# A change to a kernel

A Trainium2 kernel in raw Bass. Each change is traced through the code before it is run; then its result is given, and at the end why.

## The inputs

From the reference program:

~~~python
D_MODEL = 2048
BATCH = 1
SEQ = 256
DEPTH = 1
HEAD_DIM = 64
SCALE = HEAD_DIM ** -0.5
Q_BLOCK = 128
NORM_EPS = 1e-6
NEG = -1e30
TINY = 1e-30
DIL_GROUPS = ((128, 1), (512, 4), (2048, 16))
N_DIL_GROUPS = 3
A_HEADS = 8
A_WIDTH = A_HEADS * HEAD_DIM
B_HEADS = 16
B_KV_GROUPS = 2
B_HEADS_PER_GROUP = B_HEADS // B_KV_GROUPS
CMP_LEN = 32
CMP_STRIDE = 16
CMP_HIDDEN = 256
SEL_LEN = 64
SEL_TOPK = 16
SEL_LOCAL = 2
FORCED_SCORE = 1e6
WIN = 512
B_WIDTH = B_HEADS * HEAD_DIM
C_HEADS = 8
C_VDIM = 2 * HEAD_DIM
C_WIDTH = C_HEADS * C_VDIM
N_BUCKETS = 32
BIAS_MAX_DIST = 2048
N_BIAS_A = N_DIL_GROUPS * A_HEADS
N_BIAS_HEADS = N_BIAS_A + B_HEADS + C_HEADS
D_FF = 4 * D_MODEL
N_BRANCHES = 3
IN_SPLITS = (
    3 * N_DIL_GROUPS * A_HEADS * HEAD_DIM,
    B_HEADS * HEAD_DIM,
    6 * B_KV_GROUPS * HEAD_DIM,
    3 * B_HEADS,
    C_HEADS * 2 * HEAD_DIM,
    C_HEADS * 2 * HEAD_DIM,
    C_HEADS * C_VDIM,
    N_BRANCHES * D_MODEL,
)
IN_COLS = sum(IN_SPLITS)
def setup_inputs(seed: int = 0) -> dict:
    key = jax.random.key(seed)
    ks = jax.random.split(key, 24)
    f32 = jnp.float32
    L = DEPTH
    def w(k, shape, fan_in):
        return jax.random.normal(k, shape, f32) * fan_in ** -0.5
    def gain(k, shape):
        return 1.0 + 0.02 * jax.random.normal(k, shape, f32)
    return {
        "x": jax.random.normal(ks[0], (BATCH, SEQ, D_MODEL), f32),
        "rel_bias": 0.2 * jax.random.normal(ks[1], (N_BUCKETS, N_BIAS_HEADS), f32),
        "w_in": w(ks[2], (L, D_MODEL, IN_COLS), D_MODEL),
        "cmp_k_pos": 0.2 * jax.random.normal(ks[3], (L, CMP_LEN, HEAD_DIM), f32),
        "cmp_v_pos": 0.2 * jax.random.normal(ks[4], (L, CMP_LEN, HEAD_DIM), f32),
        "cmp_k_w1": w(ks[5], (L, CMP_LEN * HEAD_DIM, CMP_HIDDEN), CMP_LEN * HEAD_DIM),
        "cmp_k_w2": w(ks[6], (L, CMP_HIDDEN, HEAD_DIM), CMP_HIDDEN),
        "cmp_v_w1": w(ks[7], (L, CMP_LEN * HEAD_DIM, CMP_HIDDEN), CMP_LEN * HEAD_DIM),
        "cmp_v_w2": w(ks[8], (L, CMP_HIDDEN, HEAD_DIM), CMP_HIDDEN),
        "diff_lambda": 0.1 * jax.random.normal(ks[9], (L, 4, HEAD_DIM), f32),
        "diff_norm": gain(ks[10], (L, C_VDIM)),
        "w_branch_a": w(ks[11], (L, A_WIDTH, D_MODEL), A_WIDTH),
        "w_branch_b": w(ks[12], (L, B_WIDTH, D_MODEL), B_WIDTH),
        "w_branch_c": w(ks[13], (L, C_WIDTH, D_MODEL), C_WIDTH),
        "w_out": w(ks[14], (L, D_MODEL, D_MODEL), D_MODEL),
        "norm_mix_pre": gain(ks[15], (L, D_MODEL)),
        "norm_mix_post": gain(ks[16], (L, D_MODEL)),
        "norm_mlp_pre": gain(ks[17], (L, D_MODEL)),
        "norm_mlp_post": gain(ks[18], (L, D_MODEL)),
        "w_up": w(ks[19], (L, D_MODEL, D_FF), D_MODEL),
        "w_down": w(ks[20], (L, D_FF, D_MODEL), D_FF),
    }
def setup_inputs(seed=0):
    import zlib
    import numpy as np
    out = dict(_drawn_inputs(seed))
    spreads = {}
    factors = {'cmp_k_pos': 78.403,
     'diff_lambda': 3.712,
     'diff_norm': 3.6,
     'norm_mix_post': 10.626,
     'norm_mlp_pre': 36.152,
     'norm_mlp_post': 60.346,
     'cmp_v_pos': 2.842}
    for name, (base, spread) in spreads.items():
        noise = np.random.default_rng([zlib.crc32(name.encode()), seed]).standard_normal(out[name].shape)
        drawn = base * np.exp(spread * noise) if base else spread * noise
        out[name] = jnp.asarray(drawn.astype(out[name].dtype))
    for name, factor in factors.items():
        out[name] = (out[name] * factor).astype(out[name].dtype)
    return out
~~~

## The kernel

This version passes the check below. Parts that the changes do not touch are left out, as marked.

~~~python
import math
from collections import namedtuple
from contextlib import ExitStack
import concourse.bass as bass
from concourse import mybir
from concourse.alu_op_type import AluOpType as ALU
F32 = mybir.dt.float32
F32R = mybir.dt.float32r
ACT = mybir.ActivationFunctionType
AX = mybir.AxisListType.X
P = 128
D = 2048
# ... lines 13 to 16 left out
W = 512
UR = 2
RING = 4
LEAD = 3
# ... lines 21 to 27 left out
A_Q, A_K, A_V = 0, 1536, 3072
# ... lines 29 to 31 left out
B_LAST = 304
CH = KC // UR
ORDER = [("qk_a", 6, CH), ("v_a", 3, CH), ("q_b", 2, CH), ("kv_b", 2, CH), ("qk_c", 4, CH), ("v_c", 2, CH),
         ("gate", 12, CH), ("branch", 4, 10), ("out", 4, CH),
         ("up0", 8, CH), ("down0", 4, 16), ("up1", 8, CH), ("down1", 4, 16)]
U0, C0 = {}, {}
_u = _c0 = 0
for _n, _c, _k in ORDER:
    U0[_n], C0[_n] = _u, _c0
# ... lines 41 to 102 left out
class Pos:
    def __init__(self, k, per=0, i=0):
        self.k, self.per, self.i = k, per, i
    def __add__(self, n):
        return Pos(self.k + n, self.per, self.i)
    def count(self, n=0):
        if isinstance(self.i, int):
            return self.k + n + self.per * self.i
        return self.i * self.per + (self.k + n)
    def loads(self):
        r = 16 * (self.k // RING + 1)
        if isinstance(self.i, int):
            return r + 16 * (self.per // RING) * self.i
        return self.i * (16 * (self.per // RING)) + r
# ... lines 117 to 119 left out
def trunk(nc, x, rel_bias, w_in, cmp_k_pos, cmp_v_pos, cmp_k_w1, cmp_k_w2, cmp_v_w1, cmp_v_w2, diff_lambda,
# ... lines 121 to 127 left out
    def sem(name):
        if name not in sems:
            sems[name] = ctx.enter_context(nc.semaphore(name))
        return sems[name]
# ... lines 132 to 175 left out
    raw = put("ring", "raw", [P, RING, UR, W])
    w_hi = put("ring", "w_hi", [P, RING, UR, W], F32R)
    w_lo = put("ring", "w_lo", [P, RING, UR, W], F32R)
# ... lines 179 to 190 left out
    x_in = put("u", "x_in", [P, 2, D], at=0)
# ... lines 192 to 235 left out
    w_in_v = w_in.rearrange("l (c p) n -> p (l c) n", p=P)
# ... lines 237 to 244 left out
    QUERIES = {"a": q_a, "b": q_b, "c": q_c}
    KEYS = {"a": k_a, "b": k_b, "c": k_c}
    def value(p, s, d):
        pr = PAIRS[p]
        if pr.kind == "a":
            col = 512 * (p % 3) + 64 * (2 * (p // 3) + d)
            return v_a[:, s, col:col + 64]
        if pr.kind == "b":
            h, br = divmod(p - NA, 2)
            return v_b[:, s, br, 64 * (h // 4):64 * (h // 4) + 64]
        return v_c[:, s, P * (p - NAB):P * (p - NAB) + P]
    def row_part(t):
        return slice(0, P) if t == 0 else slice(P, 3 * P)
    block = ctx.enter_context(nc.Block())
    @block.sync
    def _(sp):
        def load(u, slot, view, kc, col, cols=W):
            wait(sp, sem("lo_ready"), u.count(1 - RING))
            sp.dma_start(raw[:, slot, :, 0:cols], view[:, kc:kc + UR, bass.ds(col, cols)]).then_inc(
                sem(f"raw_loaded{slot}"), 16)
# ... lines 265 to 283 stand in the diff
        with sp.Fori(0, 3) as i:
            chunk(Pos(U0["v_a"], CH, i), w_in_v, 0, CH, i * W + A_V)
        for c in range(2):
            chunk(Pos(U0["q_b"] + CH * c), w_in_v, 0, CH, B_Q + W * c)
        chunk(Pos(U0["kv_b"]), w_in_v, 0, CH, B_KV)
        chunk(Pos(U0["kv_b"] + CH), w_in_v, 0, CH, B_KV + W, B_LAST)
        with sp.Fori(0, 2) as i:
            chunk(Pos(U0["qk_c"], 2 * CH, i), w_in_v, 0, CH, i * W + C_Q)
            chunk(Pos(U0["qk_c"] + CH, 2 * CH, i), w_in_v, 0, CH, i * W + C_K)
        with sp.Fori(0, 2) as i:
            chunk(Pos(U0["v_c"], CH, i), w_in_v, 0, CH, i * W + C_V)
        def store_gates(c):
            sp.wait_ge(sem("evac_s"), Pos(S0["gate"] + 2, 2, c).count())
            sp.dma_start(gate_dram[:, bass.ds(c, 1), :].rearrange("p a n -> p (a n)"),
                         stage[:, 0, :, :].rearrange("p t n -> p (t n)")).then_inc(sem("gates_stored"), 16)
        for c in range(2):
            chunk(Pos(U0["gate"] + CH * c), w_in_v, 0, CH, M_G + W * c)
        with sp.Fori(2, 12) as i:
            chunk(Pos(U0["gate"], CH, i), w_in_v, 0, STORE_AT, i * W + M_G)
            store_gates(i - 2)
            chunk(Pos(U0["gate"] + STORE_AT, CH, i), w_in_v, UR * STORE_AT, CH - STORE_AT, i * W + M_G, s0=STORE_AT)
        def load_gates(n, b):
            sp.wait_ge(sem("gates_stored"), 16 * (4 * b + n + 1))
            wait(sp, sem("merge_done"), n - 1)
            sp.dma_start(gates_in[:, n % 2, b, :, :].rearrange("p t n -> p (t n)"), gate_dram[:, 4 * b + n, :]
                         ).then_inc(sem(f"gates_loaded{n % 2}_{b}"), 16)
        for n in range(4):
            gates_at = {4: [(0, 2)] if n else [], 6: [] if n else [(0, 2)], 7: [(1, 0)], 9: [(1, 1)]}
            for b in range(3):
                for j in range(BR_UNITS[b]):
                    before = sum(BR_UNITS[:b]) + j
                    chunk(Pos(U0["branch"] + 10 * n + before), w_br_v[b], UR * j, 1, W * n, s0=(10 * n + before) % RING)
                    if n == 0 and before == 2:
                        store_gates(10)
                    if n == 0 and before == 3:
                        sp.wait_ge(sem("o_split_lo"), 10)
# ... lines 320 to 326 left out
                            load_gates(n + ahead, branch)
        with sp.Fori(0, 4) as i:
            chunk(Pos(U0["out"], CH, i), w_out_v, 0, CH, i * W)
        def up(h, i):
            for c in range(2):
                chunk(Pos(U0[f"up{h}"] + CH * c, 2 * CH, i), w_up_v, 0, CH, i * (2 * W) + (h * DFF // 2 + W * c))
        def down(h, i):
            chunk(Pos(U0[f"down{h}"], 16, i), w_down_v, 32 * h, 16, i * W)
        for h in range(2):
            with sp.Fori(0, 4) as i:
                up(h, i)
            with sp.Fori(0, 4) as i:
                down(h, i)
        stores = 0
        for t in range(2):
            for lo, hi in RESULT_COLS[t]:
                stores += 1
                sp.wait_ge(sem("result_ready"), stores)
                sp.dma_start(out[0, t * P:(t + 1) * P, lo:hi], mid[:, t, lo:hi]).then_inc(sem("stored"), 16)
# ... lines 346 to 352 stand in the diff
        load(dmask[:, :], distance_mask)
        load(rel[:, :], rel_bias)
        load(bmask[:, :, :], block_mask)
        load(lam_rows[:, :, :], bass.AP(diff_lambda.tensor, 0, [[0, P], [HD, 4], [1, HD]]))
        load(c_gain[:, :], bass.AP(diff_norm.tensor, 0, [[1, P], [1, 1]]))
        pool.wait_ge(sem("table_ready"), 1)
        pool.dma_start(bias_table, table[:, :]).then_inc(sem("table_stored"), 16)
        pool.memset(blocks_t[:, :, :, 2 * NCMP:32], 0.0).then_inc(sem("blocks_zero"), 1)
        pool.wait_ge(sem("blocks_zero"), 1)
        pool.wait_ge(sem("table_stored"), 16)
        for p, pr in enumerate(PAIRS):
            for d in range(2):
                m = 2 * p + d
                wait(pool, sem("logits_ready"), m - 3)
                pool.dma_start(bias[:, m % 4, :], hankel[pr.row + pr.row_step * d]).then_inc(
                    sem(f"bias_loaded{m % 4}"), 16)
        def load_w1(v, i, slot):
            dst, src = ((w1k, cmp_k_w1), (w1v, cmp_v_w1))[v]
            pool.wait_ge(sem("unit_used"), XS + slot)
# ... lines 372 to 402 left out
    def _(pe):
        def unit(u, slot, hi, lo, kc, pair, cols=W, first=False, last=False, free=None):
            pe.wait_ge(sem("lo_ready"), u.count(1))
            for t in range(2):
# ... lines 407 to 409 left out
                acc = ps[:, 2 * pair + t, 0:cols]
                for k in range(UR):
                    tok = slice(t * P, (t + 1) * P)
                    a, b = first and k == 0, last and k == UR - 1
                    pe.matmul(acc, hi[:, kc + k, tok], w_hi[:, slot, k, 0:cols], start=a, stop=False)
                    pe.matmul(acc, hi[:, kc + k, tok], w_lo[:, slot, k, 0:cols], start=False, stop=False)
                    mm = pe.matmul(acc, lo[:, kc + k, tok], w_hi[:, slot, k, 0:cols], start=False, stop=b)
# ... lines 417 to 419 left out
        def chunk(u, n, hi, lo, kc, pair, cols=W, s0=0, between=(), free=None, before_last=None, ends=True):
            for j in range(n):
                if before_last and j == n - 2:
                    before_last()
                unit(u + j, (s0 + j) % RING, hi, lo, kc + UR * j, pair, cols, j == 0, ends and j == n - 1,
                     free if j == 0 else None)
                if j == 1:
                    for f in between:
                        f()
        def half_pass(u, n, hi, lo, kc, t, first=0, before=None, free=()):
            for name, value in free:
                wait(pe, sem(name), value)
            tok = slice(t * P, (t + 1) * P)
            for j in range(first, n):
# ... lines 434 to 436 left out
                slot, c = (u + j).k % RING, kc + UR * j
                for k in range(UR):
                    a, b = j == 0 and k == 0, j == n - 1 and k == UR - 1
                    pe.matmul(ps[:, t, :], hi[:, c + k, tok], w_hi[:, slot, k, :], start=a, stop=False)
                    pe.matmul(ps[:, t, :], hi[:, c + k, tok], w_lo[:, slot, k, :], start=False, stop=False)
                    mm = pe.matmul(ps[:, t, :], lo[:, c + k, tok], w_hi[:, slot, k, :], start=False, stop=b)
# ... lines 443 to 456 left out
        def first_chunk(k, u, src, ready, free, also=None):
            def pair(g):
                ready(g)
                wait(pe, sem(f"h_lo{k}"), 2 * (g - 3))
                for c in range(2):
                    for t in range(2):
                        kc = 2 * g + c
                        tr = pe.transpose(ps[:, 2 + g % 4, 256 * c + P * t:256 * c + P * t + P],
                                          src[:, t, kc * P:(kc + 1) * P], ident[:, :])
                tr.then_inc(sem(f"h_t{k}"), 1)
            warm(14)
            norm_transpose()
            pair(0)
            pair(1)
            warm(10)
            first_unit(free)
            for j in range(CH):
                if j > 0:
                    pe.wait_ge(sem(f"h_lo{k}"), 2 * j + 2)
                    unit(u + j, j % RING, h_hi, h_lo, UR * j, 0, W, False, j == CH - 1)
                if j + 2 < CH:
                    pair(j + 2)
                if also and j in also:
                    also[j]()
            pe.wait_ge(sem(f"h_lo{k}"), 2 * CH)
# ... lines 482 to 487 left out
        def columns_transpose():
# ... lines 489 to 491 left out
        def first_unit(free):
            tokens = [slice(0, P), slice(P, SEQ)]
            pe.wait_ge(sem("hi_ready"), 1)
            pe.wait_ge(sem("h_hi0"), 2)
            for t, tok in enumerate(tokens):
                for k in range(UR):
                    pe.matmul(ps[:, t, :], h_hi[:, k, tok], w_hi[:, 0, k, :], start=k == 0, stop=False)
            pe.wait_ge(sem("h_lo0"), 2)
            for t, tok in enumerate(tokens):
                for k in range(UR):
                    pe.matmul(ps[:, t, :], h_lo[:, k, tok], w_hi[:, 0, k, :], start=False, stop=False)
            pe.wait_ge(sem("lo_ready"), 1)
            for t, tok in enumerate(tokens):
                for k in range(UR):
                    mm = pe.matmul(ps[:, t, :], h_hi[:, k, tok], w_lo[:, 0, k, :], start=False, stop=False)
            mm.then_inc(sem("unit_used"), 1)
        pe.wait_ge(sem("ident_loaded"), 16)
        def bias_table_product():
            pe.wait_ge(sem("const_loaded"), 16 * 6)
            pe.matmul(ps[0:48, 6, :], rel[:, :], onehot[:, :], start=True, stop=True).then_inc(sem("table_mm"), 1)
        def stage_tiles(slot):
            return lambda q, h: stage[:, slot, h, q * P:(q + 1) * P]
        def pair_free(name, n, i=0):
            per = 2 if name.startswith("qk") else 1
            return [[("evac_v", Pos(V0[name] + n, per, i).count())], [("evac_s", Pos(S0[name] + n, per, i).count())]]
        def tiles_out(t, slot, name, n, per=0, i=0):
            e, es = Pos(V0[name] + n, per, i), Pos(S0[name] + n, per, i)
            return lambda: transposed(t, stage_tiles(slot), [("evac_v", e.count()), ("evac_s", es.count())])
        def qk(name, i, between):
# ... lines 521 to 528 stand in the diff
        with pe.Fori(1, 3) as i:
            qk("qk_a", i, [tiles_out(Pos(T0["qk_a"] - 1, 2, i), 1, "qk_a", 0, 2, i)])
        def taken(c, t):
            if c < 10:
                return ("evac_s", S0["q_b"] + c + 1) if t else ("evac_v", V0["q_b"] + c + 1)
            return "evac_s", S0["gate"] + 2 * (c - 10) + 1 + t
        def slot_half(n, t):
            c, s = divmod(n, CH)
            cols = B_LAST if c == 3 else W
            pe.wait_ge(sem("lo_ready"), XS + n + 1)
            if s == 0:
                if c == -3:
                    name, value = taken(-5, t)
                    pe.wait_ge(sem(name), value)
                elif t:
                    name, value = taken(c - 1, 0)
                    pe.wait_ge(sem(name), value)
                elif c == -2:
                    pe.wait_ge(sem("tevac_v"), 6)
# ... lines 548 to 551 left out
            acc, tok, slot = ps[:, slot_bank(c, t), 0:cols], slice(t * P, (t + 1) * P), n % RING
            for k in range(UR):
                kc = UR * s + k
                pe.matmul(acc, h_hi[:, kc, tok], w_hi[:, slot, k, 0:cols], start=kc == 0, stop=False)
                pe.matmul(acc, h_hi[:, kc, tok], w_lo[:, slot, k, 0:cols], start=False, stop=False)
                mm = pe.matmul(acc, h_lo[:, kc, tok], w_hi[:, slot, k, 0:cols], start=False, stop=kc == KC - 1)
# ... lines 558 to 585 left out
        def scores(p):
# ... lines 587 to 592 left out
            half = [slice(0, 64), slice(64, 128)]
# ... lines 594 to 634 left out
        def compress_first(v):
# ... lines 636 to 640 left out
            for c in range(KC):
                strip = slice(32 * (c % 4), 32 * (c % 4) + 32)
# ... lines 643 to 721 left out
        for n in range(4):
            for b in range(3):
# ... lines 724 to 728 left out
                chunk(Pos(U0["branch"] + 10 * n + before), BR_UNITS[b], o_hi, o_lo, BR_KC[b], BR_PAIR[b],
                      s0=(10 * n + before) % RING, between=between,
                      free=[[("evac_v", V0["branch"] + 2 * (3 * n + b - 3) + 1 + h if n else 0),
                             ("evac_s", S0["branch"] if n == 0 and b == 1 else 0)] for h in range(2)])
        def plain(name, i, n, hi, lo, between=(), before_last=None):
# ... lines 734 to 741 left out
            chunk(Pos(U0[name], n, i), n, hi, lo, 0, i if name == "out" else 0, free=free, between=between,
# ... lines 743 to 748 left out
        def mid_pair(n):
            halves, g = ([n // 4], n % 4) if n < 8 else ([0, 1], n - 4)
            for t in halves:
                name, value = MID_READY[t, g // 2]
                pe.wait_ge(sem(name), value)
            wait(pe, sem("h_lo2"), 2 * (n - 3))
            for c in range(2):
                for t in halves:
                    kc = 2 * g + c
                    tr = pe.transpose(ps[:, 2 + g % 4, 256 * c + P * t:256 * c + P * t + P],
                                      mid[:, t, kc * P:(kc + 1) * P], ident[:, :])
            tr.then_inc(sem("h_t2"), 1)
        u3 = Pos(U0["out"] + 3 * CH)
        chunk(u3, 4, h_hi, h_lo, 0, 0, free=[[("evac_v", V0["out"] + 1 + t)] for t in range(2)], ends=False)
        half_pass(u3, CH, h_hi, h_lo, 0, 0, 4)
        half_pass(u3, CH, h_hi, h_lo, 0, 1, 4, {7: lambda: [mid_pair(0), mid_pair(1)]})
        def up_first():
            u = Pos(U0["up0"])
            for t in range(2):
                for j in range(4):
                    pe.wait_ge(sem("h_lo2"), 2 * (4 * t + j) + 2)
                    pe.wait_ge(sem("lo_ready"), (u + j).count(1))
                    for k in range(UR):
                        kc, tok = UR * j + k, slice(t * P, (t + 1) * P)
# ... lines 773 to 777 left out
                    for n in ({0: [2], 1: [3], 2: [4, 5]}, {0: [6], 1: [7], 2: [8], 3: [9]})[t].get(j, ()):
                        mid_pair(n)
            for j in range(4, CH):
                pe.wait_ge(sem("h_lo2"), 2 * (j + 4) + 2)
                unit(u + j, j % RING, h_hi, h_lo, UR * j, 3, W, False, j == CH - 1)
                if j + 2 < CH:
                    mid_pair(j + 6)
# ... lines 785 to 808 left out
        chunk(u3, 12, u_hi, u_lo, 0, 0, free=[[("evac_v", V0["down1"] + 5 + t)] for t in range(2)], ends=False)
# ... lines 810 to 813 left out
    def _(act):
        def split(u, slot):
            if isinstance(u.count(), int) and u.count() >= UNITS:
                return
            act.wait_ge(sem(f"raw_loaded{slot}"), u.loads())
            wait(act, sem("unit_used"), u.count(1 - RING))
            act.activation(w_hi[:, slot, :, :], raw[:, slot, :, :], ACT.Copy).then_inc(sem("hi_ready"), 1)
        def chunk(u, n, s0=0, after=None, early=None):
            for j in range(n):
                if early and j == n - 1:
                    early()
                split(u + (j + LEAD), (s0 + j + LEAD) % RING)
                for f in (after or {}).get(j, ()):
                    f()
# ... lines 828 to 838 left out
            act.activation(dst, ps[:, T_BANK:T_BANK + 2, :].rearrange("p b (a n) -> p (b a) n", a=2), ACT.Copy,
                           scale=scale).then_inc(sem("tevac_s"), 1)
        def square(k, t, b, src):
            return act.activation(squares[:, :], src, ACT.Square, accum_out=ssq_parts[:, k, t, b])
        def root_step(k):
            act.wait_ge(sem(f"rstd_steps{k}"), 2)
            act.activation(root[:, k, :], mean[:, k, :], ACT.Sqrt).then_inc(sem(f"root{k}"), 1)
        def first_chunk(k, u, src, ready):
            def pair(g):
                act.wait_ge(sem(f"h_t{k}"), g + 1)
                for c in range(2):
                    kc = 2 * g + c
                    act.activation(h_hi[:, kc, :], ps[:, 2 + g % 4, 256 * c:256 * c + 256], ACT.Copy,
                                   scale=columns[:, 8 * k + kc:8 * k + kc + 1]).then_inc(sem(f"h_hi{k}"), 1)
            act.wait_ge(sem("columns_ready"), 1)
            for g in range(2):
                pair(g)
            if k == 0:
                split(Pos(0), 0)
# ... lines 858 to 866 stand in the diff
                square(k, t, slice(b, b + 1), src[:, t, W * b:W * b + W]).then_inc(sem(f"squared{k}"), 1)
            root_step(k)
        act.dma_start(rows64[0:16, :], norm_mix_pre.rearrange("l (c p) -> (l c) p", p=P)).then_inc(
            sem("norm_loaded"), 16)
        for dst, src in ((rows64[16:32, :], norm_mlp_pre.rearrange("l (c p) -> (l c) p", p=P)),
                         (rows64[32:48, :], cmp_k_pos.rearrange("l (c a) d -> (l c) (a d)", a=2)),
                         (rows64[48:64, :], cmp_v_pos.rearrange("l (c a) d -> (l c) (a d)", a=2))):
            act.dma_start(dst, src).then_inc(sem("columns_loaded"), 16)
        act.wait_ge(sem("ident_loaded"), 16)
        act.activation(root[:, 1, :], ident[:, 0:2], ACT.Sqrt).then_inc(sem("root_table"), 1)
        first_chunk(0, Pos(U0["qk_a"]), x_in, lambda b: act.wait_ge(sem(f"x_loaded{b}"), 16))
        act.wait_ge(sem("rstd_ready0"), 2)
        rstd_s = rstd[:, 0, 1:2]
        def tiles(t, dst, first):
            return {2: [lambda: t_out(t, dst[:, bass.ds(first + 2, 2), :])]}
        def qk(name, i, q_dst, k_dst, after):
            u = Pos(U0[name], 2 * CH, i)
            if after is not FIRST:
                chunk(u, CH, after=after)
            copy_out(stage[:, 0, 1, :], 0, (u.count(CH), 1), rstd_q[:, 1:2])
            chunk(u + CH, CH, after=tiles(Pos(T0[name], 2, i), q_dst, i * 4))
            copy_out(stage[:, 1, 1, :], 1, (u.count(2 * CH), 1), rstd_s)
        qk("qk_a", 0, q_a, k_a, FIRST)
        act.wait_ge(sem("lam_steps"), 2)
        act.activation(lam2[:, 2:4], lam2[:, 0:2], ACT.Exp).then_inc(sem("lam_exp"), 1)
        with act.Fori(1, 3) as i:
            qk("qk_a", i, q_a, k_a, tiles(Pos(T0["qk_a"] - 1, 2, i), k_a, i * 4 - 4))
        def evacuate(c):
            act.wait_ge(sem("unit_used"), XS + CH * (c + 1))
            scale = rstd_q[:, 1:2] if c in (0, 1, 4, 6) else rstd_s
            cols = B_LAST if c == 3 else W
            if c >= 8:
                act.wait_ge(sem("pv_done"), NA)
            dst = stage[:, c % 2, 1, 0:cols]
# ... lines 901 to 904 left out
            act.activation(dst, ps[:, slot_bank(c, 1), 0:cols], ACT.Copy, scale=scale).then_inc(sem("evac_s"), 1)
# ... lines 906 to 998 left out
        for n in SLOTS:
# ... lines 1000 to 1002 left out
            split(Pos(XS + n + LEAD), (s + LEAD) % RING)
# ... lines 1004 to 1019 left out
        for n in range(4):
            chunk(Pos(U0["branch"] + 10 * n), 10, s0=(10 * n) % RING, after={5: [] if n == 0 else [
# ... lines 1022 to 1043 left out
        def out_squares(t):
# ... lines 1045 to 1049 left out
            square(1, t, slice(3, 4), ps[:, t, :]).then_inc(sem("evac_s"), 1)
        def half_root(k, t, steps):
            act.wait_ge(sem(f"rstd_steps{k}"), steps)
            act.activation(root[:, k, t:t + 1], mean[:, k, t:t + 1], ACT.Sqrt).then_inc(sem(f"root{k}"), 1)
        def mid_pair(n):
            halves, g = (slice(P * (n // 4), P * (n // 4) + P), n % 4) if n < 8 else (slice(0, SEQ), n - 4)
            act.wait_ge(sem("h_t2"), n + 1)
            for c in range(2):
                kc = 2 * g + c
                act.activation(h_hi[:, kc, halves], ps[:, 2 + g % 4, 256 * c + halves.start:256 * c + halves.stop],
                               ACT.Copy, scale=columns[:, 16 + kc:17 + kc]).then_inc(sem("h_hi2"), 1)
        def mid_square(n):
            t, b = MID_ORDER[n]
            name, value = MID_READY[t, b]
            act.wait_ge(sem(name), value)
            wait(act, sem("squared2"), n)
            square(2, t, slice(b, b + 1), mid[:, t, W * b:W * b + W]).then_inc(sem("squared2"), 1)
        u3, u4 = Pos(U0["out"] + 3 * CH), Pos(U0["up0"])
        for j in range(5):
            split(u3 + (j + LEAD), (j + LEAD) % RING)
        out_squares(0)
        half_root(1, 0, 2)
        split(u4, 0)
        split(u4 + 1, 1)
        mid_pair(0)
# ... lines 1075 to 1093 stand in the diff
        def up(name, i, h):
            u, t = Pos(U0[name], 2 * CH, i), Pos(T0[name], 2, i)
            def relu(c):
                act.wait_ge(sem("half_done"), Pos(C0[name] + c + 1, 2, i).count())
                bank = 6 if name == "up0" and isinstance(i, int) and c == 0 else 2 * c
                act.activation(up_stage[:, c, 0, :], ps[:, bank, :], ACT.Relu, scale=rstd[:, 2, 0:1]).then_inc(sem("evac_s"), 1)
                act.wait_ge(sem("unit_used"), (u + CH * (c + 1)).count())
                act.activation(up_stage[:, c, 1, :], ps[:, bank + 1, :], ACT.Relu, scale=rstd[:, 2, 1:2]).then_inc(sem("evac_s"), 1)
            if not (name == "up0" and isinstance(i, int)):
                chunk(u, CH, after={2: [lambda: t_split(t + (-1), u_hi[:, bass.ds(i * 8 - 4, 4), :])]}
                      if not isinstance(i, int) else None)
            relu(0)
            chunk(u + CH, CH, after={2: [lambda: t_split(t, u_hi[:, bass.ds(i * 8, 4), :])]})
            relu(1)
        def down(h, i):
            u = Pos(U0[f"down{h}"], 16, i)
            chunk(u, 16, after={2: [lambda: t_split(Pos(T0[f"down{h}"] - 1), u_hi[:, 28:32, :])]}
                  if isinstance(i, int) and i == 0 else None)
            if h == 0:
                act.wait_ge(sem("unit_used"), u.count(16))
# ... lines 1114 to 1124 left out
        for j in range(13):
            split(u3 + (j + LEAD), (j + LEAD) % RING)
        for t in range(2):
            act.wait_ge(sem("evac_v"), V0["down1"] + 7 + t)
            act.wait_ge(sem("evac_s"), S0["down1"] + 6 + t)
            square(3, t, slice(3, 4), y[:, t, 3 * W:4 * W]).then_inc(sem("evac_s"), 1)
# ... lines 1131 to 1133 left out
    def _(dve):
        def split(u, slot):
            if isinstance(u.count(), int) and u.count() >= UNITS:
                return
            dve.wait_ge(sem("hi_ready"), u.count(1))
            wait(dve, sem("unit_used"), u.count(1 - RING))
            dve.tensor_tensor(w_lo[:, slot, :, :], raw[:, slot, :, :], w_hi[:, slot, :, :].bitcast(F32),
                              ALU.subtract).then_inc(sem("lo_ready"), 1)
        def chunk(u, n, s0=0, after=None, early=None):
            for j in range(n):
                if early and j == n - 1:
                    early()
                split(u + (j + LEAD), (s0 + j + LEAD) % RING)
                for f in (after or {}).get(j, ()):
                    f()
# ... lines 1149 to 1158 left out
        def t_split(t, dst, hi):
            dve.wait_ge(sem("tevac_s"), t.count(1))
            dve.tensor_tensor(dst, ps[:, T_BANK:T_BANK + 2, :].rearrange("p b (a n) -> p (b a) n", a=2),
                              hi.bitcast(F32), ALU.subtract).then_inc(sem("tevac_v"), 1)
        def t_split_half(t, dst, hi):
            dve.wait_ge(sem("tevac_s"), t.count(1))
            dve.scalar_tensor_tensor(dst, ps[:, T_BANK:T_BANK + 2, :].rearrange("p b (a n) -> p (b a) n", a=2), 0.5,
                                     hi.bitcast(F32), ALU.mult, ALU.subtract).then_inc(sem("tevac_v"), 1)
# ... lines 1167 to 1180 left out
            a, b, c, n = inv[:, k, :], newton[:, k, :], rstd[:, k, :], mean[:, k, :]
            chain(f"rstd_steps{k}", [
                lambda: dve.reciprocal(a, root[:, k, :]),
                lambda: dve.tensor_tensor(b, a, a, ALU.mult),
                lambda: dve.tensor_tensor(b, b, n, ALU.mult),
                lambda: dve.tensor_scalar(b, b, -0.5, 1.5, ALU.mult, ALU.add),
                lambda: dve.tensor_tensor(c, a, b, ALU.mult)])
        def first_chunk(k, u, also):
            def pair(g):
                dve.wait_ge(sem(f"h_hi{k}"), 2 * g + 2)
                for c in range(2):
                    kc = 2 * g + c
                    dve.scalar_tensor_tensor(h_lo[:, kc, :], ps[:, 2 + g % 4, 256 * c:256 * c + 256],
                                             columns[:, 8 * k + kc:8 * k + kc + 1], h_hi[:, kc, :].bitcast(F32),
                                             ALU.mult, ALU.subtract).then_inc(sem(f"h_lo{k}"), 1)
            for g in range(2):
                pair(g)
            if k == 0:
                split(Pos(0), 0)
# ... lines 1200 to 1210 stand in the diff
        dve.tensor_copy(columns[:, 0:16], ps[:, 7, 0:16]).then_inc(sem("columns_ready"), 1)
        dve.wait_ge(sem("columns_ready"), 1)
        def other_columns():
            dve.wait_ge(sem("columns_t"), 2)
            dve.tensor_copy(columns[:, 16:64], ps[:, 7, 16:64]).then_inc(sem("columns_ready"), 1)
# ... lines 1216 to 1222 stand in the diff
            dve.tensor_tensor_reduce(lam_prod[:, n, :], lam_rows[:, 2 * n, :], lam_rows[:, 2 * n + 1, :], 1.0, 0.0,
                                     ALU.mult, ALU.add, lam2[:, n:n + 1]).then_inc(sem("lam_steps"), 1)
        dve.wait_ge(sem("rstd_ready0"), 2)
        rstd_v = rstd[:, 0, 0:1]
        def tiles(t, dst, first):
            return {2: [lambda: t_out(t, dst[:, bass.ds(first, 2), :])]}
        def qk(name, i, q_dst, k_dst, after):
            u = Pos(U0[name], 2 * CH, i)
            c = Pos(C0[name], 2, i)
            if after is not FIRST:
                chunk(u, CH, after=after)
            copy_out(stage[:, 0, 0, :], 0, c.count(1), rstd_q[:, 0:1])
            chunk(u + CH, CH, after=tiles(Pos(T0[name], 2, i), q_dst, i * 4))
            copy_out(stage[:, 1, 0, :], 1, c.count(2), rstd_v)
        qk("qk_a", 0, q_a, k_a, FIRST)
        dve.wait_ge(sem("lam_exp"), 1)
        dve.scalar_tensor_tensor(neg_lam[:, :], lam2[:, 3:4], -LAM_INIT, lam2[:, 2:3], ALU.add, ALU.subtract).then_inc(
            sem("neg_lam"), 1)
        with dve.Fori(1, 3) as i:
            qk("qk_a", i, q_a, k_a, tiles(Pos(T0["qk_a"] - 1, 2, i), k_a, i * 4 - 4))
        def evacuate(c):
            dve.wait_ge(sem("half_done"), C0["q_b"] + c + 1)
            scale = rstd_q[:, 0:1] if c in (0, 1, 4, 6) else rstd_v
            cols = B_LAST if c == 3 else W
            if c >= 8:
                dve.wait_ge(sem("pv_done"), NA)
            dst = stage[:, c % 2, 0, 0:cols]
# ... lines 1250 to 1253 left out
            dve.tensor_scalar(dst, ps[:, slot_bank(c, 0), 0:cols], scale, None, ALU.mult).then_inc(sem("evac_v"), 1)
# ... lines 1255 to 1260 left out
        def double(slot, cols, first, halves=(0, 1)):
            for h in halves:
                for a in range(2):
                    last = dve.tensor_copy(dup[:, h, first:first + cols // HD, a, :],
                                           stage[:, slot, h, 0:cols].rearrange("p (q n) -> p q n", n=HD)
                                           if first != 4 else
                                           stage[:, slot, h, 256:256 + cols].rearrange("p (q n) -> p q n", n=HD))
# ... lines 1268 to 1291 left out
        def block_part(n):
# ... lines 1293 to 1295 left out
            half = slice(64 * par, 64 * par + 64)
# ... lines 1297 to 1400 left out
        def compressed():
            dve.wait_ge(sem("compressed_mm"), 1)
            for q in range(4):
                part = slice(32 * q, 32 * q + 32)
                dve.tensor_scalar(vc_diag[part, :, q, :], ps[part, 3, 64:192].rearrange("p (g n) -> p g n", g=2), 0.5,
                                  None, ALU.mult)
            for a in range(2):
                part = slice(64 * a, 64 * a + 64)
# ... lines 1409 to 1471 left out
        for n in SLOTS:
# ... lines 1473 to 1475 left out
            split(Pos(XS + n + LEAD), (s + LEAD) % RING)
# ... lines 1477 to 1515 left out
        for n in range(4):
            u0 = U0["branch"] + 10 * n
            for b in range(3):
                before = sum(BR_UNITS[:b])
                for j in range(BR_UNITS[b]):
                    split(Pos(u0 + before + j + LEAD), (10 * n + before + j + LEAD) % RING)
# ... lines 1522 to 1536 left out
        def residual(k, b, ready):
            for t in range(2):
                cols = slice(W * b, W * b + W)
                dve.scalar_tensor_tensor(mid[:, t, cols], y[:, t, cols], rstd[:, k, t:t + 1], mid[:, t, cols],
                                         ALU.mult, ALU.add).then_inc(sem(ready), 1)
        def half_first(t):
            dve.wait_ge(sem("evac_s"), S0["up0"] - 1 + t)
            chain("rstd_steps1", [
                lambda: dve.tensor_reduce(ssq[:, 1, t:t + 1], ssq_parts[:, 1, t, :], AX, ALU.add),
                lambda: dve.tensor_scalar(mean[:, 1, t:t + 1], ssq[:, 1, t:t + 1], 1.0 / D, EPS, ALU.mult, ALU.add),
                lambda: dve.tensor_scalar(newton[:, 1, t:t + 1], mean[:, 1, t:t + 1], -0.5, None, ALU.mult)])
# ... lines 1548 to 1554 left out
        def last_gained(t):
            dve.wait_ge(sem("evac_s"), S0["up0"] - 1 + t)
            dve.tensor_tensor(y[:, t, 3 * W:4 * W], ps[:, t, :], gain_row[:, 3 * W:4 * W], ALU.mult).then_inc(
                sem("evac_v"), 1)
        def mid_part(t, b):
            dve.wait_ge(sem("evac_v"), V0["up0"] - 1 + t if b == 3 else V0["up0"] - 2)
            cols = slice(W * b, W * b + W)
            dve.scalar_tensor_tensor(mid[:, t, cols], y[:, t, cols], rstd[:, 1, t:t + 1], mid[:, t, cols],
                                     ALU.mult, ALU.add).then_inc(sem("mid_ready"), 1)
        def mid_pair(n):
            halves, g = (slice(P * (n // 4), P * (n // 4) + P), n % 4) if n < 8 else (slice(0, SEQ), n - 4)
            dve.wait_ge(sem("h_hi2"), 2 * n + 2)
            for c in range(2):
                kc = 2 * g + c
                dve.scalar_tensor_tensor(h_lo[:, kc, halves],
                                         ps[:, 2 + g % 4, 256 * c + halves.start:256 * c + halves.stop],
                                         columns[:, 16 + kc:17 + kc], h_hi[:, kc, halves].bitcast(F32),
                                         ALU.mult, ALU.subtract).then_inc(sem("h_lo2"), 1)
        u3, u4 = Pos(U0["out"] + 3 * CH), Pos(U0["up0"])
        for j in range(5):
            split(u3 + (j + LEAD), (j + LEAD) % RING)
        dve.wait_ge(sem("x_again"), 32)
        half_first(0)
# ... lines 1578 to 1588 stand in the diff
        split(u4 + 3, 3)
        mid_pair(3)
        mid_pair(4)
        mid_pair(5)
# ... lines 1593 to 1607 stand in the diff
            u, t, es = Pos(U0[name], 2 * CH, i), Pos(T0[name], 2, i), Pos(S0[name], 4, i)
            def square(c):
                dve.wait_ge(sem("evac_s"), es.count(2 * c + 2))
                dve.tensor_tensor(up_stage[:, c, :, :], up_stage[:, c, :, :], up_stage[:, c, :, :], ALU.mult).then_inc(
                    sem("evac_v"), 1)
            def group(t, first):
                return {2: [lambda: t_split(t, u_lo[:, bass.ds(first, 4), :], u_hi[:, bass.ds(first, 4), :])]}
            if not (name == "up0" and isinstance(i, int)):
                chunk(u, CH, after=None if isinstance(i, int) else group(t + (-1), i * 8 - 4))
            square(0)
            chunk(u + CH, CH, after=group(t, i * 8))
            square(1)
        def gained(i):
            dve.wait_ge(sem("evac_s"), Pos(S0["down1"] + 2, 2, i).count())
            part = y[:, :, bass.ds(i * W, W)]
            dve.tensor_tensor(part, part, gain_row[:, bass.ds(i * W, W)].rearrange("p (a n) -> p a n", a=1)
                              .to_broadcast([P, 2, W]), ALU.mult).then_inc(sem("gained"), 1)
        def down(h, i):
            u = Pos(U0[f"down{h}"], 16, i)
# ... lines 1627 to 1654 left out
        for j in range(13):
            split(u3 + (j + LEAD), (j + LEAD) % RING)
# ... lines 1657 to 1659 left out
        for t in range(2):
# ... lines 1661 to 1680 left out
            for lo, hi in RESULT_COLS[t]:
                src = y[:, t, lo:hi] if lo < 3 * W else last_y[:, t, lo - 3 * W:hi - 3 * W]
                dve.scalar_tensor_tensor(mid[:, t, lo:hi], src, c, mid[:, t, lo:hi], ALU.mult, ALU.add).then_inc(
# ... lines 1684 to 1720 left out
~~~

## The check

Each version is built for the chip and then run in the instruction-level simulator with its race detector on. The run must end, and the outputs must be finite and agree with the reference within bounds. A version can fail by a data race, a semaphore race, a deadlock, NaN or inf, wrong values, a read of memory that it has not written, or a refusal by the build. The simulator fills memory that was never written with NaN and refuses most reads of bytes that still belong to an earlier tile. The race detector takes semaphore waits and drains, with what follows from them, as order. Queue order serves between TensorE's matmuls and transposes, except in the row-tile case below; on another engine it does not order a compute instruction's write after an earlier compute instruction's read, whatever the distance. It also counts as data races, when nothing orders them, two engines on one PSUM bank and 32-partition quadrant, reads included; two matmuls from different row tiles of one tiling mode into one bank and quadrant; and two Pool instructions in which different Q7 cores both read or both write the same 16 partitions, the cores being counted from each operand's start partition. A wait on an engine's compute instruction covers its earlier compute instructions. Most reads of SBUF or PSUM bytes last written under another tensor's name are refused, padding included.

## Change 1, to the kernel above

~~~diff
--- before.py
+++ after.py
@@ -265,19 +265,24 @@
         def chunk(u, view, kc, n, col, cols=W, s0=0):
             for j in range(n):
                 load(u + j, (s0 + j) % RING, view, kc + UR * j, col, cols)
-        def load_x(b):
-            sp.dma_start(x_in[:, :, W * b:W * b + W], x[0].rearrange("(t p) n -> p t n", p=P)[:, :, W * b:W * b + W]
-                         ).then_inc(sem(f"x_loaded{b}"), 16)
+        def load_x(b, lo=0, hi=W, name="x_loaded"):
+            cols = slice(W * b + lo, W * b + hi)
+            sp.dma_start(x_in[:, :, cols], x[0].rearrange("(t p) n -> p t n", p=P)[:, :, cols]).then_inc(
+                sem(f"{name}{b}"), 16)
         def qk_a(i):
             chunk(Pos(U0["qk_a"], 2 * CH, i), w_in_v, 0, CH, i * W + A_Q)
             chunk(Pos(U0["qk_a"] + CH, 2 * CH, i), w_in_v, 0, CH, i * W + A_K)
         sp.dma_start(ident[:, :], identity).then_inc(sem("ident_loaded"), 16)
-        for b in range(2):
-            load_x(b)
-            chunk(Pos(U0["qk_a"] + 2 * b), w_in_v, 2 * UR * b, 2, A_Q, s0=2 * b)
+        load_x(0, 0, W // 2, "x_first")
+        chunk(Pos(U0["qk_a"]), w_in_v, 0, 1, A_Q)
+        load_x(0, W // 2, W)
+        chunk(Pos(U0["qk_a"] + 1), w_in_v, UR, 1, A_Q, s0=1)
+        load_x(1)
+        chunk(Pos(U0["qk_a"] + 2), w_in_v, 2 * UR, 2, A_Q, s0=2)
         load_x(2)
+        chunk(Pos(U0["qk_a"] + 4), w_in_v, 4 * UR, 2, A_Q)
         load_x(3)
-        chunk(Pos(U0["qk_a"] + 4), w_in_v, 4 * UR, 4, A_Q)
+        chunk(Pos(U0["qk_a"] + 6), w_in_v, 6 * UR, 2, A_Q, s0=2)
         chunk(Pos(U0["qk_a"] + CH), w_in_v, 0, CH, A_K)
         with sp.Fori(1, 3) as i:
             qk_a(i)
@@ -346,7 +351,7 @@
         sp.wait_ge(sem("stored"), stores * 16)
     @block.gpsimd
     def _(pool):
-        pool.wait_ge(sem("raw_loaded1"), 16)
+        pool.wait_ge(sem("raw_loaded0"), 32)
         def load(dst, src, name="const_loaded"):
             pool.dma_start(dst, src).then_inc(sem(name), 16)
         load(onehot[:, :], bucket_onehot)
@@ -521,8 +526,8 @@
             chunk(Pos(U0[name], 2 * CH, i), CH, h_hi, h_lo, 0, 0, between=between, free=pair_free(name, -1, i))
             chunk(Pos(U0[name] + CH, 2 * CH, i), CH, h_hi, h_lo, 0, 1, free=pair_free(name, 0, i),
                   between=[tiles_out(Pos(T0[name], 2, i), 0, name, 1, 2, i)])
-        first_chunk(0, Pos(U0["qk_a"]), x_in, lambda g: pe.wait_ge(sem(f"x_loaded{g // 2}"), 16), None,
-                    {2: columns_transpose, 3: bias_table_product})
+        first_chunk(0, Pos(U0["qk_a"]), x_in, lambda g: pe.wait_ge(sem(f"x_loaded{g // 2}" if g else "x_first0"), 16), None,
+                    {2: columns_transpose, 5: bias_table_product})
         pe.wait_ge(sem("table_ready"), 1)
         pe.wait_ge(sem("columns_ready"), 1)
         chunk(Pos(U0["qk_a"] + CH), CH, h_hi, h_lo, 0, 1, between=[tiles_out(Pos(T0["qk_a"]), 0, "qk_a", 1)])
@@ -858,9 +863,9 @@
                 split(Pos(1), 1)
                 split(Pos(2), 2)
             for j in range(CH):
-                split(u + (j + LEAD), (j + LEAD) % RING)
                 if j + 2 < CH:
                     pair(j + 2)
+                split(u + (j + LEAD), (j + LEAD) % RING)
                 t, b = j % 2, j // 2
                 ready(b)
                 wait(act, sem(f"squared{k}"), j)
@@ -1075,19 +1080,31 @@
         mid_pair(1)
         split(u4 + 2, 2)
         out_squares(1)
+        half_root(1, 1, 8)
         mid_pair(2)
         split(u4 + 3, 3)
-        half_root(1, 1, 8)
         mid_pair(3)
         mid_square(0)
         mid_pair(4)
         mid_pair(5)
         mid_square(1)
-        for j in range(4, CH + LEAD):
-            if j + 2 < 12:
-                mid_pair(j + 2)
+        mid_pair(6)
+        split(u4 + 4, 0)
+        mid_pair(7)
+        mid_square(2)
+        mid_pair(8)
+        split(u4 + 5, 1)
+        mid_square(3)
+        mid_pair(9)
+        split(u4 + 6, 2)
+        mid_square(4)
+        mid_pair(10)
+        split(u4 + 7, 3)
+        mid_square(5)
+        mid_pair(11)
+        for j in range(CH, CH + LEAD):
             split(u4 + j, j % RING)
-            if j - 2 < 8:
+            if j < 10:
                 mid_square(j - 2)
         root_step(2)
         act.wait_ge(sem("rstd_steps2"), 7)
@@ -1200,11 +1217,11 @@
                 split(Pos(1), 1)
                 split(Pos(2), 2)
             for j in range(CH):
-                split(u + (j + LEAD), (j + LEAD) % RING)
                 if j + 2 < CH:
                     if j in also:
                         also[j]()
                     pair(j + 2)
+                split(u + (j + LEAD), (j + LEAD) % RING)
             rstd_first(k, f"squared{k}", 8)
             rstd_second(k)
         dve.wait_ge(sem("columns_t"), 1)
@@ -1216,7 +1233,8 @@
         def make_table():
             dve.wait_ge(sem("table_mm"), 1)
             dve.tensor_tensor(table[:, :], ps[0:48, 6, :], dmask[:, :], ALU.add).then_inc(sem("table_ready"), 1)
-        first_chunk(0, Pos(U0["qk_a"]), {4: other_columns, 5: make_table})
+        first_chunk(0, Pos(U0["qk_a"]), {4: other_columns})
+        make_table()
         dve.tensor_scalar(rstd_q[:, :], rstd[:, 0, :], SCALE, None, ALU.mult).then_inc(sem("rstd_ready0"), 1)
         dve.tensor_scalar(rstd_half[:, :], rstd[:, 0, :], 0.5, None, ALU.mult).then_inc(sem("rstd_ready0"), 1)
         for n in range(2):
@@ -1578,11 +1596,11 @@
         half_second(0)
         mid_part(0, 0)
         split(u4, 0)
+        mid_pair(0)
         split(u4 + 1, 1)
-        mid_pair(0)
         mid_pair(1)
+        half_first(1)
         split(u4 + 2, 2)
-        half_first(1)
         mid_pair(2)
         half_second(1)
         mid_part(1, 0)
@@ -1593,15 +1611,22 @@
         mid_part(1, 1)
         mid_part(0, 2)
         mid_part(1, 2)
-        for j in range(4, CH + LEAD):
-            if j + 2 < 12:
-                mid_pair(j + 2)
+        last_gained(0)
+        mid_pair(6)
+        last_gained(1)
+        mid_pair(7)
+        split(u4 + 4, 0)
+        mid_pair(8)
+        mid_part(0, 3)
+        split(u4 + 5, 1)
+        mid_pair(9)
+        mid_part(1, 3)
+        split(u4 + 6, 2)
+        mid_pair(10)
+        split(u4 + 7, 3)
+        mid_pair(11)
+        for j in range(CH, CH + LEAD):
             split(u4 + j, j % RING)
-            if j < 6:
-                last_gained(j - 4)
-            if j == 6:
-                mid_part(0, 3)
-                mid_part(1, 3)
         rstd_first(2, "squared2", 8)
         rstd_second(2)
         def up(name, i):
~~~

### Trace

1. The hunks.
 - SP: `load_x` takes a column range and a semaphore name. x block 0 comes in two halves (`x_first0`, `x_loaded0`), and weight loads 0..7 are interleaved differently.
 - Pool: the opening wait goes from `raw_loaded1` 16 to `raw_loaded0` 32.
 - PE: pair 0 waits on `x_first0`. `bias_table_product` (PSUM bank 6) moves from j=2+1 to j=5.
 - ACT and DVE `first_chunk`: `pair(j+2)` now precedes the split.
 - ACT mid phase: `half_root(1, 1, 8)` comes earlier, and splits, pairs and squares are unrolled.
 - DVE: `make_table` follows `first_chunk`. The mid phase is reordered around `half_first(1)`, `last_gained` and `mid_part(t, 3)`.

2. Do the new SP calls cover the same bytes? `load_x(0, 0, W // 2, "x_first")` covers columns 0..255, `load_x(0, W // 2, W)` covers 256..511, and blocks 1, 2, 3 are whole. Weight units: 0 (kc 0, slot 0), 1 (kc 2, slot 1), 2-3 (kc 4, 6; slots 2, 3), 4-5 (kc 8, 10; slots 0, 1), 6-7 (kc 12, 14; slots 2, 3). Every unit keeps its slot u mod 4 and its kc. All sixteen kc values are covered.

3. Who reads x block 0? PE pair g reads kc 2g and 2g+1. Pair 0 reads columns 0..255 after `x_first0`. Pair 1 reads 256..511 after `x_loaded0` (1 // 2 = 0). Pairs 2 and 3 wait on `x_loaded1`. ACT's square of block 0 reads all 512 columns but waits by name on `x_loaded0` only. Is the first half unordered? ACT has already run `act.wait_ge(sem(f"h_t{k}"), g + 1)` for pair 0. That increment follows PE's wait on `x_first0`, so the order carries over. Each semaphore gets one DMA of 16, so no partial count can be met by another DMA.

4. Can SP stall? Units 0..3 and blocks 0..2 need no `lo_ready`. Unit 4 needs 1, unit 5 needs 2, then `load_x(3)`, then unit 6 needs 3 and unit 7 needs 4. DVE splits units 0, 1 and 2 before its loop, so block 3 is issued without help from the loop. PE pair 6, at j=4, finds it. Unit 7 needs the split of unit 3, at DVE's j=0, after `pair(2)`.

5. Does pair-before-split form a cycle? PE at j runs unit j, then pair j+2. At j=0, `first_unit` needs h pair 0 and split 0, both done before the loops, then pair 2 is transposed. ACT pair 2 waits `h_t0` 3 and is satisfied. DVE pair 2 waits `h_hi0` 6. Then split 3 needs `unit_used` 0. At j=3, PE unit 3 needs split 3 (from j=0) and h pair 3 (from j=1). PE pair 5 needs `h_lo0` 4, and ACT split 6 needs `unit_used` 3. At j=7 no pair is left, and split 10 needs `unit_used` 7, that is unit 6. PE always needs split j, made three trips earlier, so no cycle forms.

6. The Pool wait: `raw_loaded0` reaches 32 after units 0 and 4. Unit 4 is issued only after `lo_ready` 1, which follows unit 0's landing, so the two DMAs never share the count in flight. Unit 8 waits `lo_ready` 5, after unit 4. The DMA page warns about in-flight DMAs sharing a semaphore; here they are serial. Pool then issues onehot, dmask, rel, bmask, lam_rows and c_gain: six loads, matching `16 * 6`. No printed step before unit 4 needs a constant from Pool.

7. The table at j=5. PE waits `const_loaded` 96, writes `ps[0:48, 6, :]` and signals `table_mm`. Pair transposes use banks 2 to 5 and units 6 and 7 use banks 0 and 1. Does something overwrite bank 6 before the late `make_table` reads it? PE runs `pe.wait_ge(sem("table_ready"), 1)` before the K chunk and its transposes, which closes that. The body of `warm` is left out, but its calls all come before unit 0.

8. Does moving `make_table` deadlock? DVE first needs `squared0` 8 and `root0`. ACT's squares need x and its splits, the last being split 10 with `unit_used` 7. PE reaches units 6 and 7 once Pool's constants land, and waits `table_ready` only afterwards. None of PE, ACT and DVE waits on the table inside that stretch. `dmask` and, later, `lam_rows` are covered through `table_mm`, which follows PE's wait for all six loads. `make_table` still follows `other_columns`, so `table_ready` still covers that bank 7 read, which `columns_ready` 1 alone would not.

9. Mid phase, early part. Does `half_root(1, 1, 8)` before `mid_pair(2)` block? The step count 8 falls in `half_first(1)`, whose three steps follow three from `half_first(0)` and the left-out `half_second(0)`; the order of these calls is kept. DVE reaches `half_first(1)` after `mid_pair(1)`, before split u4+2. It needs ACT's `out_squares(1)`, issued before the root. DVE `mid_pair(0)` and `mid_pair(1)` need `h_hi2` 2 and 4, from ACT pairs already issued. DVE does not need ACT `mid_pair(2)` before `half_first(1)`. The wait also still stands between `out_squares(1)` and `mid_square(0)`, which share `squares`.

10. Mid phase, middle. PE t=0: j0 then pair 2; j1, pair 3; j2, pairs 4 and 5. t=1: j0, pair 6; j1, pair 7; j2, pair 8; j3, pair 9. Then unit 4, pair 10; unit 5, pair 11. ACT pair 6 needs `h_t2` 7, so PE t=1 j0 with `h_lo2` 10 (DVE pair 4) and block (1,1), written by DVE `mid_part(1, 1)` before its pair 6. ACT split 4 wants `unit_used` u4+1; the increment in PE's first four units is in left-out lines, but unit 0 finishes at t=1 j0. Split 5 comes after pair 8, so unit 1 is used; split 6 after pair 9, unit 2 used; split 7 after pair 10, unit 3 used.

11. DVE against this: split 4 sits before pair 8 and ACT's split 4 precedes ACT pair 7, so it is available. PE pair 10 needs block 3 of both halves: `mid_part(0, 3)` after DVE pair 8, `mid_part(1, 3)` after DVE pair 9. PE unit 4 needs `h_lo2` 18 (pair 8) and split 4. PE unit 5 needs `h_lo2` 20 and split 5, which DVE issues before pair 9. Pair 11 follows, and ACT split 7 needs no unit beyond 3. No cycle.

12. Squares: `mid_square` 2..7 are all issued once (2..5 unrolled, j=8 gives 6, j=9 gives 7). MID_ORDER is left out. A square of block 3 at index 4 or later would follow ACT pair 9, enough for `mid_part(1, 3)`. Squares 2 and 3 come after more pairs than before, so they wait on no later work than before.

13. `last_gained(t)` reads banks 0 and 1 after the squares signalled `evac_s`. PE's up work there is in pair 3, banks 6 and 7. The two `evac_v` increments keep their order, and `mid_part(t, 3)` waits V0-1+t. Transposes reuse bank 2+g%4 under `h_lo2` 2(n-3), unchanged. Writes to `h_hi` for token half 1 wait `h_t2` 5, after PE's last out unit in order.

14. Weighing: no fault found. The riskiest new access is ACT's square over x block 0 without its own wait on `x_first0`; it is closed by ACT's `h_t0` wait, which follows PE's wait on that semaphore. The long unrolled interleave is the next risk, and it traced free of cycles. The forecast is a pass.

Verdict before the run: it passes the check (chance of passing: 90 in 100).

### Result

The version passed the check. It also gave the right result on a Trainium2 chip.

## Why change 1 passed

A near version failed with a semaphore race:

~~~text
SemaphoreRace: PE (I-1754) waits for semaphore $101 x_loaded0 >= 16, which can be met by SP (I-143) (incremented it to 16) and also by SP (I-145) (incremented it to 32): on hardware the wait may pass after either.
~~~

From that version to this one:

~~~diff
--- before.py
+++ after.py
@@ -266,13 +266,13 @@
             for j in range(n):
                 load(u + j, (s0 + j) % RING, view, kc + UR * j, col, cols)
-        def load_x(b, lo=0, hi=W):
+        def load_x(b, lo=0, hi=W, name="x_loaded"):
             cols = slice(W * b + lo, W * b + hi)
             sp.dma_start(x_in[:, :, cols], x[0].rearrange("(t p) n -> p t n", p=P)[:, :, cols]).then_inc(
-                sem(f"x_loaded{b}"), 16)
+                sem(f"{name}{b}"), 16)
         def qk_a(i):
             chunk(Pos(U0["qk_a"], 2 * CH, i), w_in_v, 0, CH, i * W + A_Q)
             chunk(Pos(U0["qk_a"] + CH, 2 * CH, i), w_in_v, 0, CH, i * W + A_K)
         sp.dma_start(ident[:, :], identity).then_inc(sem("ident_loaded"), 16)
-        load_x(0, 0, W // 2)
+        load_x(0, 0, W // 2, "x_first")
         chunk(Pos(U0["qk_a"]), w_in_v, 0, 1, A_Q)
         load_x(0, W // 2, W)
@@ -527,5 +527,5 @@
             chunk(Pos(U0[name] + CH, 2 * CH, i), CH, h_hi, h_lo, 0, 1, free=pair_free(name, 0, i),
                   between=[tiles_out(Pos(T0[name], 2, i), 0, name, 1, 2, i)])
-        first_chunk(0, Pos(U0["qk_a"]), x_in, lambda g: pe.wait_ge(sem(f"x_loaded{g // 2}"), 32 if g == 1 else 16), None,
+        first_chunk(0, Pos(U0["qk_a"]), x_in, lambda g: pe.wait_ge(sem(f"x_loaded{g // 2}" if g else "x_first0"), 16), None,
                     {2: columns_transpose, 5: bias_table_product})
         pe.wait_ge(sem("table_ready"), 1)
@@ -880,5 +880,5 @@
         act.wait_ge(sem("ident_loaded"), 16)
         act.activation(root[:, 1, :], ident[:, 0:2], ACT.Sqrt).then_inc(sem("root_table"), 1)
-        first_chunk(0, Pos(U0["qk_a"]), x_in, lambda b: act.wait_ge(sem(f"x_loaded{b}"), 16 if b else 32))
+        first_chunk(0, Pos(U0["qk_a"]), x_in, lambda b: act.wait_ge(sem(f"x_loaded{b}"), 16))
         act.wait_ge(sem("rstd_ready0"), 2)
         rstd_s = rstd[:, 0, 1:2]
~~~

The place most easily broken is the split of x block 0 into two DMAs, with no wait between them on SP. In the near version both halves incremented `x_loaded0`, and pair 0's reader waited on it at 16.

The message says PE's wait `x_loaded0 >= 16` can be met by I-143 (to 16) or I-145 (to 32). These are likely `load_x(0, 0, W // 2)` and `load_x(0, W // 2, W)`. The DMA page agrees: a DMA's increment arrives as per-engine shares. With both in flight, the second's shares can bring the count to 16 before columns 0 to 255 have fully landed.

Here `load_x(0, 0, W // 2, "x_first")` increments `x_first0`, and pair 0 waits on it through `if g else "x_first0"`. The second half alone raises `x_loaded0`, to 16, for pair 1.

ACT's first square reads all of block 0 while naming only `x_loaded0`. It is still ordered after the first half, because ACT has already waited on `h_t0`, which PE raises after its own wait on `x_first0`.

The new `raw_loaded0` 32 wait is sound because it counts units 0 and 4, and SP issues unit 8, the next to raise that semaphore, only after `lo_ready` 5, which follows the landing of both. The near version's shared count was not run on a chip.

The trace in hindsight. The forecast was right. Step 3 decided it: one DMA of 16 per semaphore, and ACT ordered through `h_t0`. Step 6 checked the shared count on `raw_loaded0`: there the DMAs are serial. The recounts agree, among them `unit_used` 7 for split 10, `h_lo2` 10, 18 and 20, the step count 8, and pairs 10 and 11.

Steps 7, 8, 9, 10 and 12 lean on left-out lines: the body of `warm`, `rstd_first`, `half_second`, the `unit_used` increment in the first four up units, and `MID_ORDER`. The pass settles for the simulator that the reordered middle phase does not deadlock or race; the chip run gave the right result.

To carry over. When one load is split into two DMAs that may be in flight together, check that each has its own semaphore wherever a reader waits for the first alone. Then check that every reader of the whole range is ordered after both, directly or through another engine's wait.
